# A change to a kernel

A Trainium2 kernel in raw Bass. Each change is traced through the code before it is run; then its result is given, and at the end why.

## The inputs

From the reference program:

~~~python
D_MODEL = 1024
BATCH = 1
SEQ = 256
DEPTH = 2
GRID_W = 64
CTX_LEN = 256
HEAD_DIM = 64
ATTN_SCALE = HEAD_DIM ** -0.5
NA_HEADS = 8
NA_WIDTH = NA_HEADS * HEAD_DIM
WIN_ROWS = 8
WIN_COLS = 16
QCOL_BLK = 16
KCOL_BAND = QCOL_BLK + WIN_COLS
POOL_WINDOWS = (2, 4, 8, 16)
POOL_GROUPS = 4
POOL_GW = 128
POOL_WIDTH = POOL_GROUPS * POOL_GW
SWA_HEADS = 8
SWA_KV_HEADS = 2
SWA_GROUP = SWA_HEADS // SWA_KV_HEADS
SWA_WIDTH = SWA_HEADS * HEAD_DIM
SWA_KV_WIDTH = SWA_KV_HEADS * HEAD_DIM
SWA_WINDOW = 128
SWA_BLK = 128
ROPE_THETA = 10000.0
ROPE_AXIS_DIM = HEAD_DIM // 2
N_BRANCHES = 3
BRANCH_W = 512
IN_DIM = 3 * NA_WIDTH + POOL_WIDTH + SWA_WIDTH + 2 * SWA_KV_WIDTH + N_BRANCHES * D_MODEL
N_GROUPS = 4
EXP_PER_GROUP = 8
N_EXPERTS = N_GROUPS * EXP_PER_GROUP
TOP_K = 2
D_EXPERT = 512
MOE_BLK = 128
N_MOD = 6
NORM_EPS = 1e-6
NEG_INF = -1e30
kernel_name = 'hybrid_natten_pool_swa_hmoe_dit'
_drawn_inputs = setup_inputs
def setup_inputs(seed: int = 0) -> dict:
    key = jax.random.key(seed)
    ks = jax.random.split(key, 23)
    f32 = jnp.float32
    def nrm(k, shape, std):
        return jax.random.normal(k, shape, f32) * std
    D = D_MODEL
    return {
        'x': nrm(ks[0], (BATCH, SEQ, D), 1.0),
        'c': nrm(ks[1], (BATCH, D), 1.0),
        'ctx': nrm(ks[2], (BATCH, CTX_LEN, D), 1.0),
        'c_ctx': nrm(ks[3], (D,), 1.0),
        'w_mod': nrm(ks[4], (DEPTH, D, N_MOD * D), D ** -0.5),
        'b_mod': nrm(ks[5], (DEPTH, N_MOD * D), 0.02),
        'norm1_g': 1.0 + nrm(ks[6], (DEPTH, D), 0.02),
        'norm2_g': 1.0 + nrm(ks[7], (DEPTH, D), 0.02),
        'w_in': nrm(ks[8], (DEPTH, D, IN_DIM), D ** -0.5),
        'rpb_a': nrm(ks[9], (DEPTH, NA_HEADS, 2 * WIN_ROWS - 1, 2 * WIN_COLS - 1), 0.5),
        'w_pool': nrm(ks[10], (DEPTH, POOL_GROUPS, POOL_GW, POOL_GW), POOL_GW ** -0.5),
        'pool_scale': 1.0 + nrm(ks[11], (DEPTH, POOL_WIDTH), 0.1),
        'sink_c': nrm(ks[12], (DEPTH, SWA_HEADS), 1.0),
        'w_branch': nrm(ks[13], (DEPTH, N_BRANCHES, BRANCH_W, D), BRANCH_W ** -0.5),
        'w_out': nrm(ks[14], (DEPTH, D, D), D ** -0.5),
        'w_router_group': nrm(ks[15], (DEPTH, D, N_GROUPS), D ** -0.5),
        'b_router_group': nrm(ks[16], (DEPTH, N_GROUPS), 0.01),
        'w_router_expert': nrm(ks[17], (DEPTH, D, N_EXPERTS), D ** -0.5),
        'b_router_expert': nrm(ks[18], (DEPTH, N_EXPERTS), 0.01),
        'w_exp_gate': nrm(ks[19], (DEPTH, N_EXPERTS, D, D_EXPERT), D ** -0.5),
        'w_exp_up': nrm(ks[20], (DEPTH, N_EXPERTS, D, D_EXPERT), D ** -0.5),
        'w_exp_down': nrm(ks[21], (DEPTH, N_EXPERTS, D_EXPERT, D), D_EXPERT ** -0.5),
        'final_g': 1.0 + nrm(ks[22], (D,), 0.02),
    }
def setup_inputs(seed=0):
    import zlib
    import numpy as np
    out = dict(_drawn_inputs(seed))
    spreads = {}
    factors = {'sink_c': 8.0, 'b_router_expert': 4.341, 'final_g': 8.031, 'b_router_group': 2.904}
    for name, (base, spread) in spreads.items():
        noise = np.random.default_rng([zlib.crc32(name.encode()), seed]).standard_normal(out[name].shape)
        drawn = base * np.exp(spread * noise) if base else spread * noise
        out[name] = jnp.asarray(drawn.astype(out[name].dtype))
    for name, factor in factors.items():
        out[name] = (out[name] * factor).astype(out[name].dtype)
    return out
~~~

## The kernel

This version passes the check below. Parts that the changes do not touch are left out, as marked.

~~~python
from contextlib import ExitStack
import concourse.bass as bass
from concourse import mybir
F32 = mybir.dt.float32
F32R = mybir.dt.float32r
BF16 = mybir.dt.bfloat16
I32 = mybir.dt.int32
U32 = mybir.dt.uint32
ALU = mybir.AluOpType
ACT = mybir.ActivationFunctionType
AX = mybir.AxisListType.X
P = 128
D = 1024
KC = D // P
SEQ = 256
NTOK = 2 * SEQ
DEPTH = 2
HD = 64
SBUF_TOP = 229344
HEADS = 8
ROWS, GW = 4, 64
SCALE = HD ** -0.5
IN_TILES = 5888 // P
COLS = {"aq": 0, "ak": 4, "av": 8, "u": 12, "cq": 16, "ck": 20, "cv": 21, "g": 22}
N_MOD = 6
MB = 384
MOD_BLOCKS, MBC = N_MOD * D // MB, MB // P
FIRST_MODS = -(-2 * D // MB)
EPS = 1e-6
NEG = -1e30
RPB_REPEATS = GW + 1
NG, EPG = 4, 8
NE = NG * EPG
FE = 512
BLK = 64
HALF = BLK // 2
LATENT, CONTEXT = slice(0, SEQ), slice(SEQ, NTOK)
CONST_COLS = {"ident": 128, "rot": 128, "mean": 128, "cos": 256, "sin": 256, "colok": 64, "colneg": 64,
# ... lines 39 to 43 left out
NCONST = _at
class Signal:
    def __init__(self, sem, counts):
        self.sem, self.counts, self.n, self.seen = sem, counts, 0, {}
    def tick(self, *step, by=1):
        self.n += by
        self.seen[step] = self.n
        return by
    def at(self, *step):
        return self.counts[step] if self.counts else 1
def mixer_jobs(l):
# ... lines 55 to 93 left out
    if both:
        jobs += [("ys", 0, 3)] + [("ys", 1, k) for k in range(4)]
    return jobs
def hybrid_block(nc, t, out, counts=None):
    signals = {}
    y_rows = nc.dram_tensor("y_rows", (3 * NTOK + BLK, D), F32).ap()
    w_branch = t["w_branch"].rearrange("l b k n -> l (b k) n")
    ctx = ExitStack()
    with ctx:
        def sb(name, shape, dt=F32):
            return ctx.enter_context(nc.sbuf_tensor(name, shape, dt))
        def signal(name):
            s = Signal(ctx.enter_context(nc.semaphore(name)), counts and counts[name])
            signals[name] = s
            return s
        def placed(name, shape, at, dt=F32):
            return nc.alloc_sbuf_tensor_at(name, shape, dt, offset=at)
        MOE_AT = SBUF_TOP - 96 * 1024
        ARENA_AT = MOE_AT - 46 * 1024
        HT_AT = ARENA_AT - 4 * KC * NTOK
        WS_AT = HT_AT - 3 * 4 * D
        xt = sb("xt", [P, KC, NTOK])
        ht = placed("ht", [P, KC, NTOK], HT_AT)
        arena = placed("arena", [P, 46 * 256], ARENA_AT)
        moe = placed("moe", [P, 96 * 256], MOE_AT)
        ws = placed("ws", [P, 3, 8, P], WS_AT)
        aux = sb("aux", [P, 4, 512])
        mrow = sb("mrow", [P, 512])
        ident, rot, mean_w = sb("ident", [P, P]), sb("rot", [P, P]), sb("mean_w", [P, P])
        cos, sin = sb("cos", [P, SEQ]), sb("sin", [P, SEQ])
        colok, colneg = sb("colok", [P, GW]), sb("colneg", [P, GW])
        edge = sb("edge", [P, 4, 16])
# ... lines 126 to 142 left out
        ps = ctx.enter_context(nc.psum_tensor("ps", [P, 8, 512], F32))
        def part(base, kib, size, *dims, dt=F32):
            v = base[:, int(kib * 256):int((kib + size) * 256)]
            if dt is not F32:
                v = v.bitcast(dt)
            if len(dims) == 2:
                v = v.rearrange("p (a b) -> p a b", b=dims[1])
            if len(dims) == 3:
                v = v.rearrange("p (a b c) -> p a b c", b=dims[1], c=dims[2])
            return v
# ... lines 153 to 162 left out
        ysb = [part(arena, 40 + 2 * i, 2) for i in range(3)]
        sq_tile = [part(arena, 32 + 4 * i, 4, KC, P) for i in range(2)]
        yg = [[part(arena, 16 + 8 * i + 4 * k, 4) for k in range(2)] for i in range(2)]
        act_g = [aux[:, i, 0:256] for i in range(3)]
        r = part(arena, 16, 8)
        place1 = part(arena, 33, 1)[:, 0:4 * (NE + 2)].rearrange("p (t e) -> p t e", t=4)
        wgu = [moe[:, 48 * 256 * i:(48 * i + 32) * 256].rearrange("p (k g n) -> p k g n", k=KC, g=2) for i in range(2)]
        wd = [part(moe, 48 * i + 32, 16, 4, D) for i in range(2)]
        mw = [part(moe, 12 * i, 12, KC, MB) for i in range(2)]
        w_hi = placed("w_hi", [P, 2, KC, P], MOE_AT + 24 * 1024, F32R)
        w_lo = placed("w_lo", [P, 3, KC, P], WS_AT, F32R)
        ys_hi = placed("ys_hi", [P, 12, NTOK], MOE_AT, F32R)
        ys_lo = [placed(f"y{b}_lo", [P, 4, NTOK], ARENA_AT + kib * 1024, F32R) for b, kib in enumerate((0, 24, 32))]
        ht_hi = placed("ht_hi", [P, KC, NTOK], MOE_AT + 32 * 1024, F32R)
        ht_lo = placed("ht_lo", [P, KC, NTOK], HT_AT, F32R)
        mt_hi = placed("mt_hi", [P, KC, NTOK], MOE_AT + 48 * 1024, F32R)
        mt_lo = placed("mt_lo", [P, KC, NTOK], ARENA_AT + 8 * 1024, F32R)
# ... lines 180 to 189 left out
        aux_flat = aux[:, :, :].rearrange("p a b -> p (a b)")
        pad = [aux_flat[:, i * 544:(i + 1) * 544].rearrange("p (s n) -> p s n", s=2) for i in range(2)]
        bias = [aux[:, i, :].rearrange("p (q r k) -> p q r k", q=2, r=ROWS) for i in range(4)]
        tile_bank, score_bank = [ps[:, i, :] for i in range(2)], ps[:, 2:4, :]
        prob_bank = ps[:, 4:6, :].rearrange("p b (k q) -> p (b k) q", q=SEQ)
        pv_bank, misc = ps[:, 6, :], ps[:, 7, :]
        names = """ident_in mean_in consts_in rows_in_done vecs_in router_in swa_in wst0 wst1 wst2 mwt0 mwt1 bias0 bias1 bias2
            bias3 gu_in0 gu_in1 wd_in0 wd_in1 y_saved0 y_saved1 yo_saved yt_saved yg_got0 yg_got1 out_saved
            in_turned in_copied prep vec_ready cond_silu cond_turned cond_cols sq_done mean_done rstd_sqrt
            rstd_done norm_mul norm_add h_hi h_lo w_hi_set w_lo_set mt_hi_set mt_lo_set vt_done vt_copied
            tile_done tile_copied rope_done rope_out qk_done max_done exp_done scaled pt_done pt_copied_d
            pt_copied_a pv_done pv_copied modp_done modp_copied modt_done mod_summed mod_ready pooled
            pool_done pool_copied bias_ready gate_done gate_tanh ys_hi_set ys_lo_set branches_ab branch_done
            merged out_done added dchain achain pchain logits_t logits_copied logits_done hturn_done
            hrow_copied r_exp r_onehot r_pos r_exp_done routed pick_set picko_set dest_set xt_done xt_copied
            gu_done silu_done hid_done0 hid_done1 hidt_done hidt_copied down_done0 down_done1 y_copied0
            y_copied1 xto_done xto_copied guo_done siluo_done hido_done hidto_done hidto_copied downo_done
            yo_copied comb_half comb comb_turned comb_added fin_scaled fin_turned fin_copied""".split()
        g = {n: signal(n) for n in names}
        ws_in = [g[f"wst{i}"] for i in range(3)]
        mw_in = [g[f"mwt{i}"] for i in range(2)]
        bias_in = [g[f"bias{i}"] for i in range(4)]
        gu_in, wd_in = [g["gu_in0"], g["gu_in1"]], [g["wd_in0"], g["wd_in1"]]
        y_saved = [g["y_saved0"], g["y_saved1"]]
        yg_got = [g["yg_got0"], g["yg_got1"]]
        hid_done, down_done = [g["hid_done0"], g["hid_done1"]], [g["down_done0"], g["down_done1"]]
        y_copied = [g["y_copied0"], g["y_copied1"]]
        def width(l):
            return NTOK if l == 0 else SEQ
        def streams(l):
            return [(0, LATENT), (1, CONTEXT)] if l == 0 else [(0, LATENT)]
        def kt_of(kind, h):
            return (ck[HD * (h % 2):HD * (h % 2) + HD, h // 4, :] if kind == "c"
                    else ak[HD * (h % 2):HD * (h % 2) + HD, h // 2, :])
        def q_of(kind):
            return cq if kind == "c" else aq
        def v_of(kind, h, tile):
            return (cv[:, tile, HD * (h // 4):HD * (h // 4) + HD] if kind == "c"
                    else av[:, tile, HD * h:HD * h + HD])
        def stream_items(l):
            items, now, later = [], [], []
            for j in mixer_jobs(l):
                if j[0] == "qk":
                    items += now
                    now, later = later, []
                if j[0] == "tile":
                    a = COLS[j[1]] + j[2]
                    items.append((t["w_in"][l, :, a * P:(a + 1) * P].rearrange("(k p) n -> p k n", p=P), 8, j))
                    items += now
                    now = []
                if j[0] == "pool":
                    items.append((t["w_pool"][l].rearrange("g c e -> c g e"), 4, j))
                if j[0] == "modp":
                    later.append((None, 0, j))
            items += now + later
            for n in range(KC):
                a = COLS["g"] + 16 + n
                items.append((t["w_in"][l, :, a * P:(a + 1) * P].rearrange("(k p) n -> p k n", p=P), 8, ("g2", n)))
                for b0, m in ((0, 8), (8, 4)):
                    items.append((w_branch[l, b0 * P:(b0 + m) * P, n * P:(n + 1) * P].rearrange("(k p) n -> p k n", p=P),
                                  m, ("wb", b0, n)))
            for n in range(KC):
                items.append((t["w_out"][l, :, n * P:(n + 1) * P].rearrange("(k p) n -> p k n", p=P), 8, ("wo", n)))
            return items
        def plan_banks():
            order = [("in", c) for c in range(KC)]
            for l in range(DEPTH):
                for j in mixer_jobs(l):
                    if j[0] == "tile":
                        order.append((l,) + j[1:])
                    if j[0] == "pool":
                        order += [(l, "pool", gr) for gr in range(4)]
                order += [(l, "g2", n) for n in range(KC)] + [(l, "wo", n) for n in range(KC)]
            return {step: i % 2 for i, step in enumerate(order)}
        tile_banks = plan_banks()
        ws_slots, split_order = {}, []
        for l in range(DEPTH):
            for _, _, j in stream_items(l):
                if j[0] != "modp":
                    ws_slots[(l, j)] = len(ws_slots) % 3
                if j[0] in ("tile", "g2", "wo") or (j[0] == "wb" and l == 0):
                    split_order.append((l, j))
        split_at = {item: i for i, item in enumerate(split_order)}
        def ws_release(l, job):
            if job[0] == "tile":
                return g["tile_done"], (l, job[1], job[2])
            if job[0] == "pool":
                return g["pool_done"], (l, 3)
            if job[0] == "g2":
                return g["gate_done"], (l, job[1])
            if job[0] == "wb" and job[1] == 0 and l == 0:
                return g["branches_ab"], (l, job[2])
            if job[0] == "wb":
                return g["branch_done"], (l, job[2])
            return g["out_done"], (l, job[1])
        block = ctx.enter_context(nc.Block())
        @block.sync
        def _(sp):
            def const(name, dst):
                a, b = CONST_AT[name]
                sp.dma_start(dst, t["consts"][:, a:b]).then_inc(g["consts_in"].sem, g["consts_in"].tick(name, by=16))
            for i, (src, c) in enumerate((("x", 0), ("ctx", 2))):
                sp.dma_start(rows_in[:, c:c + 2, :], t[src][0].rearrange("(t p) d -> p t d", p=P)) \
                    .then_inc(g["rows_in_done"].sem, g["rows_in_done"].tick(i, by=16))
            a, b = CONST_AT["ident"]
            sp.dma_start(ident[:, :], t["consts"][:, a:b]).then_inc(g["ident_in"].sem, g["ident_in"].tick(by=16))
            a, b = CONST_AT["mean"]
            sp.dma_start(mean_w[:, :], t["consts"][:, a:b]).then_inc(g["mean_in"].sem, g["mean_in"].tick(by=16))
            sp.dma_start(vec_rows[0:96, 0, :], t["b_mod"].rearrange("l (a p) -> (l a) p", p=P)) \
                .then_inc(g["vecs_in"].sem, g["vecs_in"].tick(0, by=16))
            for i, (name, n) in enumerate((("norm1_g", 16), ("norm2_g", 16), ("final_g", 8), ("pool_scale", 8))):
                src = t[name].rearrange("(a p) -> a p", p=P) if name == "final_g" else t[name].rearrange("l (a p) -> (l a) p", p=P)
                at = (0, 16, 32, 40)[i]
                sp.dma_start(vec_rows[at:at + n, 1, :], src).then_inc(g["vecs_in"].sem, g["vecs_in"].tick(1 + i, by=16))
            sp.dma_start(cond_rows[0:1, :], t["c"]).then_inc(g["vecs_in"].sem, g["vecs_in"].tick(5, by=16))
            sp.dma_start(cond_rows[1:2, :], t["c_ctx"].rearrange("(a d) -> a d", a=1)) \
                .then_inc(g["vecs_in"].sem, g["vecs_in"].tick(6, by=16))
            sp.dma_start(sink[:, :, :].rearrange("p l h -> p (l h)"),
                         t["sink_c"].rearrange("l h -> (l h)").partition_broadcast(P)) \
                .then_inc(g["vecs_in"].sem, g["vecs_in"].tick(7, by=16))
            mods = []
            def load_mod(l, n):
                i = len(mods)
                mods.append((l, n))
                if i >= 2:
                    sp.wait_ge(g["modp_done"].sem, g["modp_done"].at(*mods[i - 2]))
                sp.dma_start(mw[i % 2], t["w_mod"][l, :, n * MB:(n + 1) * MB].rearrange("(k p) n -> p k n", p=P)) \
                    .then_inc(mw_in[i % 2].sem, mw_in[i % 2].tick(l, n, by=16))
            def load_expert(e_src, slot, pieces=range(6)):
                for i in pieces:
                    if i < 4:
                        ks = slice(4 * (i // 2), 4 * (i // 2) + 4)
                        w = (t["w_exp_gate"], t["w_exp_up"])[i % 2]
                        sp.dma_start(wgu[slot][:, ks, i % 2, :], e_src(w).rearrange("(k p) n -> p k n", p=P)[:, ks, :]) \
                            .then_inc(gu_in[slot].sem, 16)
                    else:
                        ks = slice(2 * (i - 4), 2 * (i - 4) + 2)
                        sp.dma_start(wd[slot][:, ks, :], e_src(t["w_exp_down"]).rearrange("(k p) n -> p k n", p=P)[:, ks, :]) \
                            .then_inc(wd_in[slot].sem, 16)
            for n in range(FIRST_MODS):
                load_mod(0, n)
            for name, dst in (("rot", rot), ("cos", cos), ("sin", sin), ("colok", colok),
                              ("colneg", colneg), ("small", small), ("slots1", slots1)):
                const(name, dst[:, :])
            const("edge", edge[:, :, :].rearrange("p a b -> p (a b)"))
            const("tri", arena[:, 0:P])
            held = []
            for l in range(DEPTH):
                for src, m, job in stream_items(l):
                    if job[0] == "modp":
                        load_mod(job[1], job[2])
                    else:
                        slot = len(held) % 3
                        if len(held) >= 3:
                            last, step = held[-3]
                            sp.wait_ge(last.sem, last.at(*step))
                        sp.dma_start(ws[:, slot, 0:m, :], src).then_inc(ws_in[slot].sem, ws_in[slot].tick(l, job, by=16))
                        held.append(ws_release(l, job))
                sp.wait_ge(g["out_done"].sem, g["out_done"].at(l, KC - 1))
                load_expert(lambda w: w[l, 0], 0)
                load_expert(lambda w: w[l, 1], 1)
                with sp.Fori(1, NE // 2) as i:
                    for slot in range(2):
                        def source(w):
                            return w[l, bass.ds(2 * i + slot, 1)].rearrange("a k n -> (a k) n")
                        sp.wait_ge(g["hidt_done"].sem, NE * l + 2 * i + slot - 1)
                        load_expert(source, slot, range(4))
                        sp.wait_ge(down_done[slot].sem, 16 * l + i)
                        load_expert(source, slot, range(4, 6))
            sp.wait_ge(g["fin_copied"].sem, g["fin_copied"].at(1))
            sp.wait_ge(g["prep"].sem, g["prep"].at("fin", 1))
            sp.dma_start(out[0].rearrange("(t p) d -> p t d", p=P), hr[:, 0:2, :]) \
                .then_inc(g["out_saved"].sem, g["out_saved"].tick(0, by=16))
            sp.wait_ge(g["out_saved"].sem, 16)
        @block.tensor
        def _(pe):
            free = {}
            def claim(bank):
                if bank in free:
                    s, step = free.pop(bank)
                    pe.wait_ge(s.sem, s.at(*step))
            def next_tile_bank(*step):
                claim(tile_banks[step])
                return tile_banks[step]
            def product(l, job, bank, cols, hi, lo, ready=None, rows=range(KC), hi_at=0):
                slot, w = ws_slots[(l, job)], w_hi[:, split_at[(l, job)] % 2]
                pe.wait_ge(g["w_lo_set"].sem, g["w_lo_set"].at(l, job))
                for i, k in enumerate(rows):
                    if ready:
                        pe.wait_ge(g[ready].sem, g[ready].at(l, k))
                    a_hi, a_lo = hi[:, hi_at + i, 0:cols], lo[:, i, 0:cols]
                    pe.matmul(ps[:, bank, 0:cols], w[:, k, :], a_hi, start=(i == 0), stop=False)
                    pe.matmul(ps[:, bank, 0:cols], w[:, k, :], a_lo, start=False, stop=False)
                    mm = pe.matmul(ps[:, bank, 0:cols], w_lo[:, slot, k, :], a_hi, start=False, stop=(k == rows[-1]))
                return mm
            def weights(l, job):
                slot = ws_slots[(l, job)]
                pe.wait_ge(ws_in[slot].sem, ws_in[slot].at(l, job))
                return ws[:, slot]
            pe.wait_ge(g["ident_in"].sem, 16)
            pe.wait_ge(g["rows_in_done"].sem, 32)
            for c in range(KC):
                bank = next_tile_bank("in", c)
# ... lines 393 to 395 left out
                free[bank] = (g["prep"], ("xt", c)) if c % 2 else (g["in_copied"], (c,))
            pe.wait_ge(g["vecs_in"].sem, 16 * 8)
            pe.transpose(misc[:, 0:96], vec_rows[0:96, 0, :], ident[0:96, 0:96])
            pe.transpose(misc[:, 96:144], vec_rows[0:48, 1, :], ident[0:48, 0:48])
# ... lines 400 to 406 left out
            def modp(l, n):
                i = n_mod[0]
                n_mod[0] += 1
                claim(7)
                pe.wait_ge(mw_in[i % 2].sem, mw_in[i % 2].at(l, n))
                for k in range(KC):
                    q = k % 4
                    mm = pe.matmul(misc[32 * q:32 * q + 32, 0:MB], cond[:, k, :], mw[i % 2][:, k, :], start=(k < 4), stop=(k >= 4))
                mm.then_inc(g["modp_done"].sem, g["modp_done"].tick(l, n))
                free[7] = (g["modp_copied"], (l, n))
            def modt(l, n):
                claim(7)
                for q in range(MBC):
                    mm = pe.transpose(misc[:, q * P:(q + 1) * P], mrow[:, q * P:(q + 1) * P], ident[:, :])
                mm.then_inc(g["modt_done"].sem, g["modt_done"].tick(l, n))
                free[7] = (g["mod_summed"], (l, n))
            def mean(l, which, c):
                w = width(l) if which != "n1" else NTOK
                if c == 0:
                    claim(6)
                pe.wait_ge(g["sq_done"].sem, g["sq_done"].at(l, which, c))
                pe.matmul(pv_bank[:, 0:w], mean_w[:, :], sq[c % 3][:, 0:w], start=(c == 0), stop=(c == KC - 1)) \
                    .then_inc(g["mean_done"].sem, g["mean_done"].tick(l, which, c))
                if c == KC - 1:
                    free[6] = (g["rstd_sqrt"], (l, which))
            pe.wait_ge(g["mean_in"].sem, 16)
            for c in range(KC):
                mean(0, "n1", c)
# ... lines 435 to 437 left out
            for l in range(DEPTH):
                w_all = width(l)
                if l == 0:
                    pe.wait_ge(g["consts_in"].sem, g["consts_in"].at("tri"))
                for j in mixer_jobs(l):
                    if j[0] == "tile":
# ... lines 444 to 537 left out
                    bank = next_tile_bank(l, "g2", n)
# ... lines 539 to 562 left out
                    bank = next_tile_bank(l, "wo", n)
# ... lines 564 to 569 left out
                mean(l, "n2", KC - 1)
                pe.wait_ge(g["router_in"].sem, g["router_in"].at(l, 3))
                claim(6)
                for k in range(KC):
# ... lines 574 to 602 left out
                def pick_x(dst_bank, picks, sem, chunks=range(KC)):
                    for c in chunks:
                        for tile in range(nt):
                            mm = pe.matmul(ps[:, dst_bank, c * BLK:(c + 1) * BLK], hr[:, tile, c * P:(c + 1) * P], picks[:, tile, :],
                                           start=(tile == 0), stop=(tile == nt - 1))
                    if chunks[-1] == KC - 1:
                        mm.then_inc(sem, 1)
                def gate_up(bank, xs, w, sem):
                    for k in range(KC):
                        for j in range(2):
                            mm = pe.matmul(ps[BLK * j:BLK * j + BLK, bank, :].rearrange("p (g n) -> p g n", g=2), xs[:, k, :],
                                           w[:, k, :, 256 * j:256 * j + 256], start=(k == 0), stop=(k == KC - 1))
                    mm.then_inc(sem, 1)
                def turn_h(bank, src, sem):
                    for c in range(2):
                        mm = pe.transpose(ps[:, bank, c * P:(c + 1) * P], src[:, c * P:(c + 1) * P], ident[:, :])
                    mm.then_inc(sem, 1)
                def down(bank, src, w, sem):
                    for k in range(4):
                        for j in range(2):
                            mm = pe.matmul(ps[BLK * j:BLK * j + BLK, bank, :], src[:, k % 2, BLK * (k // 2):BLK * (k // 2) + BLK],
                                           w[:, k, 512 * j:512 * j + 512], start=(k == 0), stop=(k == 3))
                    mm.then_inc(sem, 1)
# ... lines 626 to 666 left out
                def mean_tile(tile):
                    if tile == 0:
                        claim(6)
                    pe.wait_ge(g["sq_done"].sem, g["sq_done"].at(*after, tile))
                    for c in range(KC):
                        mm = pe.matmul(pv_bank[:, tile * P:(tile + 1) * P], mean_w[:, :], sq_tile[tile % 2][:, c, :],
                                       start=(c == 0), stop=(c == KC - 1))
                    mm.then_inc(g["mean_done"].sem, g["mean_done"].tick(*after, tile))
# ... lines 675 to 698 left out
        def _(act):
            def chain(ins):
                ins.then_inc(g["achain"].sem, g["achain"].tick())
                act.wait_ge(g["achain"].sem, g["achain"].n)
            for c in range(1, KC, 2):
                act.wait_ge(g["in_turned"].sem, g["in_turned"].at(c))
                nc.scalar.activation(xt[:, c, :], tile_bank[c % 2], ACT.Copy).then_inc(g["prep"].sem, g["prep"].tick("xt", c))
            act.wait_ge(g["vecs_in"].sem, 16 * 8)
            nc.scalar.activation(cond_rows[0:2, :], cond_rows[0:2, :], ACT.Silu).then_inc(g["cond_silu"].sem, g["cond_silu"].tick(0))
            def modp_copy(l, n):
                act.wait_ge(g["modp_done"].sem, g["modp_done"].at(l, n))
                prev = (l, n - 1) if n else (l - 1, MOD_BLOCKS - 1)
                if prev[0] >= 0:
                    act.wait_ge(g["modt_done"].sem, g["modt_done"].at(*prev))
                nc.scalar.activation(mrow[:, 0:MB], misc[:, 0:MB], ACT.Copy).then_inc(g["modp_copied"].sem, g["modp_copied"].tick(l, n))
            def squares(l, which):
                w = width(l) if which != "n1" else NTOK
# ... lines 716 to 726 left out
                root(l, which, KC - 1)
            def root(l, which, last):
                w = width(l) if which != "n1" else NTOK
                act.wait_ge(g["mean_done"].sem, g["mean_done"].at(l, which, last))
                nc.scalar.activation(rs[:, 0:w], pv_bank[:, 0:w], ACT.Sqrt, bias=eps[:, 0:1]) \
                    .then_inc(g["rstd_sqrt"].sem, g["rstd_sqrt"].tick(l, which))
            def round_weights(l, job, ahead=2):
                i = split_at[(l, job)] + ahead
                if i < len(split_order) and split_order[i][0] == l and (l == 0 or split_order[i][1] != ("g2", 1) or job[0] == "g2"):
                    round_item(i)
            def round_item(i):
                item = split_order[i]
                slot = ws_slots[item]
                act.wait_ge(ws_in[slot].sem, ws_in[slot].at(*item))
                if i >= 2:
                    last, step = ws_release(*split_order[i - 2])
                    act.wait_ge(last.sem, last.at(*step))
                m = 4 if item[1][:2] == ("wb", 8) else KC
                nc.scalar.activation(w_hi[:, i % 2, 0:m], ws[:, slot, 0:m, :], ACT.Copy) \
                    .then_inc(g["w_hi_set"].sem, g["w_hi_set"].tick(*item))
            def shift(l, which, first):
                for c in range(KC):
                    act.wait_ge(g["norm_mul"].sem, g["norm_mul"].at(l, which, c))
                    both = streams(0) if which == "n1" else streams(l)
                    for s, cols in both:
                        ins = nc.scalar.activation(ht[:, c, cols], ht[:, c, cols], ACT.Identity,
                                                   bias=modv[:, l, s, first + c:first + c + 1])
                    ins.then_inc(g["norm_add"].sem, g["norm_add"].tick(l, which, c))
                    if which == "n1":
                        act.wait_ge(g["norm_add"].sem, g["norm_add"].at(l, which, c))
                        nc.scalar.activation(ht_hi[:, c, :], ht[:, c, :], ACT.Copy) \
                            .then_inc(g["h_hi"].sem, g["h_hi"].tick(l, c))
            for l in range(DEPTH):
# ... lines 760 to 847 left out
                def round_merged(n):
                    act.wait_ge(g["merged"].sem, g["merged"].at(l, n))
                    nc.scalar.activation(mt_hi[:, n, 0:w_all], mt[:, n, 0:w_all], ACT.Copy) \
                        .then_inc(g["mt_hi_set"].sem, g["mt_hi_set"].tick(l, n))
# ... lines 852 to 855 left out
                    nc.scalar.activation(aux[:, n % 2, 0:w_all], ps[:, tile_banks[(l, "g2", n)], 0:w_all], ACT.Tanh, scale=0.5) \
# ... lines 857 to 881 left out
                for step in range(2):
                    act.wait_ge(g["r_exp"].sem, g["r_exp"].at(l, "in", step))
                    buf = r[:, 256:256 + 4 * nt] if step == 0 else r[:, 288:288 + nt]
                    nc.scalar.activation(buf, buf, ACT.Exp).then_inc(g["r_exp_done"].sem, g["r_exp_done"].tick(l, step))
                act.wait_ge(g["routed"].sem, g["routed"].at(l))
                nb = w_all // BLK
                def save_rows(src, row, signal, first=0, rows=BLK):
                    for j in range(2):
                        at = BLK * j + first
                        act.dma_start(y_rows[bass.ds(row, rows), j * 512:(j + 1) * 512], src[at:at + rows, :]) \
                            .then_inc(signal.sem, 16)
# ... lines 893 to 945 left out
                def square_tile(tile):
                    act.wait_ge(g["comb_added"].sem, g["comb_added"].at(l, tile))
                    if tile >= 2:
                        act.wait_ge(g["mean_done"].sem, g["mean_done"].at(*after, tile - 2))
                    nc.scalar.activation(sq_tile[tile % 2], xt[:, :, tile * P:(tile + 1) * P], ACT.Square) \
                        .then_inc(g["sq_done"].sem, g["sq_done"].tick(*after, tile))
# ... lines 952 to 966 left out
        def _(dve):
            v = nc.vector
            def chain(ins):
                ins.then_inc(g["dchain"].sem, g["dchain"].tick())
                dve.wait_ge(g["dchain"].sem, g["dchain"].n)
# ... lines 972 to 981 left out
            def mod_sum(l, n):
                dve.wait_ge(g["modt_done"].sem, g["modt_done"].at(l, n))
                cols = slice(MBC * n, MBC * n + MBC)
                v.tensor_reduce(modv[:, l, :, cols], misc[:, 0:MB].rearrange("p (q j r) -> p r q j", q=MBC, j=4)[:, 0:2], AX, ALU.add) \
                    .then_inc(g["mod_summed"].sem, g["mod_summed"].tick(l, n))
                dve.wait_ge(g["mod_summed"].sem, g["mod_summed"].at(l, n))
                bm = colv[:, 48 * l + MBC * n:48 * l + MBC * n + MBC].unsqueeze(1).broadcast_to([P, 2, MBC])
                v.tensor_tensor(modv[:, l, :, cols], modv[:, l, :, cols], bm, ALU.add) \
                    .then_inc(g["mod_ready"].sem, g["mod_ready"].tick(l, n))
            def leave_weights(l, job, ahead=2):
                i = split_at[(l, job)] + ahead
                if i < len(split_order) and split_order[i][0] == l and (l == 0 or split_order[i][1] != ("g2", 1) or job[0] == "g2"):
                    leave_item(i)
            def leave_item(i):
                item = split_order[i]
                dve.wait_ge(g["w_hi_set"].sem, g["w_hi_set"].at(*item))
                m = 4 if item[1][:2] == ("wb", 8) else KC
                v.tensor_tensor(w_lo[:, ws_slots[item], 0:m], ws[:, ws_slots[item], 0:m, :], w_hi[:, i % 2, 0:m].bitcast(F32),
                                ALU.subtract).then_inc(g["w_lo_set"].sem, g["w_lo_set"].tick(*item))
            def gains(l, norm):
                dve.wait_ge(g["mod_ready"].sem, g["mod_ready"].at(l, (MOD_BLOCKS if l or norm else FIRST_MODS) - 1))
                first = KC * (1 + 3 * norm)
                for s in range(2):
                    ins = v.scalar_tensor_tensor(gain[:, norm, s, :], modv[:, l, s, first:first + KC], 1.0,
                                                 colv[:, 96 + 16 * norm + KC * l:96 + 16 * norm + KC * (l + 1)], ALU.add, ALU.mult)
                if norm:
                    chain(v.tensor_scalar(half_gate[:, :, :], modv[:, l, :, 2 * KC:3 * KC], 0.5, None, ALU.mult))
                else:
                    chain(ins)
            def reciprocal_rms(l, which):
                w = width(l) if which != "n1" else NTOK
                dve.wait_ge(g["rstd_sqrt"].sem, g["rstd_sqrt"].at(l, which))
                v.reciprocal(rs[:, 0:w], rs[:, 0:w]).then_inc(g["rstd_done"].sem, g["rstd_done"].tick(l, which))
                dve.wait_ge(g["rstd_done"].sem, g["rstd_done"].at(l, which))
            def leave_h(l, c):
                dve.wait_ge(g["h_hi"].sem, g["h_hi"].at(l, c))
                v.tensor_tensor(ht_lo[:, c, :], ht[:, c, :], ht_hi[:, c, :].bitcast(F32), ALU.subtract) \
                    .then_inc(g["h_lo"].sem, g["h_lo"].tick(l, c))
# ... lines 1020 to 1038 left out
            for l in range(DEPTH):
# ... lines 1040 to 1047 left out
                if l == 0:
                    dve.wait_ge(g["consts_in"].sem, g["consts_in"].at("tri"))
                    chain(v.tensor_copy(tri_b[:, :], arena[:, 0:P]))
                last_tr = {}
                for j in mixer_jobs(l):
# ... lines 1053 to 1071 left out
                    elif j[0] == "qk":
# ... lines 1073 to 1076 left out
                        if s == "x" and h == 0:
                            if kind == "c":
                                dve.wait_ge(g["swa_in"].sem, g["swa_in"].at(l))
                                dve.wait_ge(g["rope_out"].sem, g["rope_out"].at(l, "cq", 3))
                        if kind == "a" and s == "x":
# ... lines 1082 to 1126 left out
                def leave_merged(n):
                    dve.wait_ge(g["mt_hi_set"].sem, g["mt_hi_set"].at(l, n))
                    v.tensor_tensor(mt_lo[:, n, 0:w_all], mt[:, n, 0:w_all], mt_hi[:, n, 0:w_all].bitcast(F32), ALU.subtract) \
                        .then_inc(g["mt_lo_set"].sem, g["mt_lo_set"].tick(l, n))
# ... lines 1131 to 1156 left out
                        ins = v.scalar_tensor_tensor(xt[:, n, cols], ps[:, tile_banks[(l, "wo", n)], cols], half_gate[:, s, n:n + 1],
                                                     xt[:, n, cols], ALU.mult, ALU.add)
# ... lines 1159 to 1165 left out
                def tmp(at, *dims):
                    a = r[:, at:at + dims[0] * (dims[1] if len(dims) > 1 else 1)]
                    return a.rearrange("p (a b) -> p a b", b=dims[1]) if len(dims) > 1 else a
                def spread(a, m):
                    return a.unsqueeze(2).broadcast_to([P, nt, m])
# ... lines 1171 to 1185 left out
                down4, down8 = small[:, 0:4], small[:, 4:12]
                dve.wait_ge(g["router_in"].sem, g["router_in"].at(l, 3))
                chain(v.tensor_tensor(lg, misc[:, 0:64 * nt].rearrange("p (t n) -> p t n", n=64)[:, :, 0:36],
                                      br[:, :].unsqueeze(1).broadcast_to([P, nt, 36]), ALU.add))
                def top_one_hot(values, best, score, order, top, out, m):
                    chain(v.tensor_reduce(best, values, AX, ALU.max))
                    chain(v.tensor_tensor(score, values, spread(best, m), ALU.is_ge))
                    chain(v.tensor_tensor(score, score, order.unsqueeze(1).broadcast_to([P, nt, m]), ALU.mult))
                    chain(v.tensor_reduce(top, score, AX, ALU.max))
                    chain(v.tensor_tensor(out, score, spread(top, m), ALU.is_equal))
# ... lines 1196 to 1220 left out
                def set_pick(i, e, first, signal):
                    v.tensor_tensor(pick[i][:, 0:nt, :], place1[:, 0:nt, bass.ds(e, 1)].broadcast_to([P, nt, BLK]),
                                    slots1[:, bass.ds(first, BLK)].unsqueeze(1).broadcast_to([P, nt, BLK]), ALU.is_equal) \
                        .then_inc(signal.sem, 1)
# ... lines 1225 to 1277 left out
                def add_tile(tile):
                    cols, s = slice(tile * P, (tile + 1) * P), tile // 2
                    dve.wait_ge(g["comb_turned"].sem, g["comb_turned"].at(l, tile))
                    for c in range(KC):
                        ins = v.scalar_tensor_tensor(xt[:, c, cols], ps[:, 2 + 2 * (tile % 2) + c // 4, (c % 4) * P:(c % 4 + 1) * P],
                                                     modv[:, l, s, 5 * KC + c:5 * KC + c + 1], xt[:, c, cols], ALU.mult, ALU.add)
                    ins.then_inc(g["comb_added"].sem, g["comb_added"].tick(l, tile))
# ... lines 1285 to 1298 left out
        def _(pool):
            q = nc.gpsimd
            def chain(ins):
                ins.then_inc(g["pchain"].sem, g["pchain"].tick())
                pool.wait_ge(g["pchain"].sem, g["pchain"].n)
            for l in range(DEPTH):
# ... lines 1305 to 1308 left out
                for i, (dst, src) in enumerate((
# ... lines 1310 to 1312 left out
                        (br[:, NG:], t["b_router_expert"][l].partition_broadcast(P)))):
                    pool.dma_start(dst, src).then_inc(g["router_in"].sem, g["router_in"].tick(l, i, by=16))
                pool.wait_ge(g["norm_mul"].sem, g["norm_mul"].at(l, "n1", KC - 1))
                a, b = CONST_AT["swa"]
                pool.dma_start(aux[:, 3, :], t["consts"][:, a:b]).then_inc(g["swa_in"].sem, g["swa_in"].tick(l, by=16))
                ns = w_all // SEQ
                uv = u.rearrange("p g (s n) -> p g s n", n=SEQ)
# ... lines 1320 to 1373 left out
def constants():
    import numpy as np
    c = np.zeros((P, NCONST), np.float32)
    def put(name, a):
        lo, hi = CONST_AT[name]
        a = np.asarray(a, np.float32).reshape(P, -1)
        c[:, lo:lo + a.shape[1]] = a
    p = np.arange(P)
    put("ident", np.eye(P))
    rot = np.zeros((P, P))
    for m in range(P):
        rot[m + 16 if m % 32 < 16 else m - 16, m] = -1.0 if m % 32 < 16 else 1.0
    put("rot", rot)
    put("mean", np.full((P, P), 1.0 / D))
    tok = np.arange(SEQ)
    inv = (np.float32(10000.0) ** (-np.arange(0, 32, 2, dtype=np.float32) / np.float32(32))).astype(np.float32)
    where = np.where((p % 64 < 32)[:, None], (tok // GW)[None, :], (tok % GW)[None, :]).astype(np.float32)
    ang = where * inv[p % 16][:, None]
    put("cos", np.cos(ang))
    put("sin", np.sin(ang))
    col = np.arange(GW)
    start = np.clip(col - 8, 0, GW - 16)
    ok = (col[None, :] >= start[:, None]) & (col[None, :] < start[:, None] + 16)
    ok = np.concatenate([ok, ok])
    put("colok", ok)
    put("colneg", np.where(ok, 0.0, NEG))
    edge = np.ones((4, 16))
    for g in range(4):
        w = 2 << g
        for i in range(8):
            edge[g, i] = w / min(w, i + w // 2)
            edge[g, 8 + i] = w / min(w, 8 - i + w // 2)
    put("edge", np.broadcast_to(edge.reshape(1, 64), (P, 64)))
    small = np.zeros((P, 32))
    small[:, 0:4] = 4 - np.arange(4)
    small[:, 4:12] = 8 - np.arange(8)
    put("small", small)
    key = np.arange(SEQ)
    put("swa", np.stack([np.where(np.abs(key[None, :] - (128 * q + p)[:, None]) <= 128, 0.0, NEG) for q in range(2)], 1))
    put("tri", p[:, None] < p[None, :])
    put("slots1", np.broadcast_to(1 + np.arange(512), (P, 512)))
    return c
_INS = ["x", "c", "ctx", "c_ctx", "w_mod", "b_mod", "norm1_g", "norm2_g", "w_in", "rpb_a", "w_pool", "pool_scale",
        "sink_c", "w_branch", "w_out", "w_router_group", "b_router_group", "w_router_expert", "b_router_expert",
        "w_exp_gate", "w_exp_up", "w_exp_down", "final_g"]
def kernel(**inputs):
    import numpy as _np
    import concourse.bacc as _bacc
    from concourse import mybir as _mybir
    from concourse.bass_utils import run_bass_kernel_spmd as _run
    arrays = {f"in_{n}_dram": _np.ascontiguousarray(inputs[n]) for n in _INS}
    arrays["in_rpb_a_dram"] = _np.tile(inputs["rpb_a"], (1, 1, 1, RPB_REPEATS))
    arrays["in_consts_dram"] = constants()
    def build(counts):
        nc = _bacc.Bacc("TRN2", target_bir_lowering=False, num_devices=1)
        t = {n[3:-5]: nc.dram_tensor(n, a.shape, _mybir.dt.from_np(a.dtype), kind="ExternalInput").ap() for n, a in arrays.items()}
        out = nc.dram_tensor("out_0_dram", (1, SEQ, D), F32, kind="ExternalOutput").ap()
        return nc, hybrid_block(nc, t, out, counts)
    _, counts = build(None)
    nc, _ = build(counts)
    r = _run(nc, [arrays], core_ids=[0])
    return r.results[0]["out_0_dram"]
~~~

## The check

Each version is built for the chip and then run in the instruction-level simulator with its race detector on. The run must end, and the outputs must be finite and agree with the reference within bounds. A version can fail by a data race, a semaphore race, a deadlock, NaN or inf, wrong values, a read of memory that it has not written, or a refusal by the build. The simulator fills memory that was never written with NaN and refuses most reads of bytes that still belong to an earlier tile. The race detector takes semaphore waits and drains, with what follows from them, as order. Queue order serves between TensorE's matmuls and transposes, except in the row-tile case below; on another engine it does not order a compute instruction's write after an earlier compute instruction's read, whatever the distance. It also counts as data races, when nothing orders them, two engines on one PSUM bank and 32-partition quadrant, reads included; two matmuls from different row tiles of one tiling mode into one bank and quadrant; and two Pool instructions in which different Q7 cores both read or both write the same 16 partitions, the cores being counted from each operand's start partition. A wait on an engine's compute instruction covers its earlier compute instructions. Most reads of SBUF or PSUM bytes last written under another tensor's name are refused, padding included.

## Change 1, to the kernel above

~~~diff
--- before.py
+++ after.py
@@ -26,6 +26,7 @@
 MB = 384
 MOD_BLOCKS, MBC = N_MOD * D // MB, MB // P
 FIRST_MODS = -(-2 * D // MB)
+WEIGHT_SLOTS = 6
 EPS = 1e-6
 NEG = -1e30
 RPB_REPEATS = GW + 1
@@ -111,12 +112,12 @@
         MOE_AT = SBUF_TOP - 96 * 1024
         ARENA_AT = MOE_AT - 46 * 1024
         HT_AT = ARENA_AT - 4 * KC * NTOK
-        WS_AT = HT_AT - 3 * 4 * D
+        WS_AT = HT_AT - WEIGHT_SLOTS * 4 * D
         xt = sb("xt", [P, KC, NTOK])
         ht = placed("ht", [P, KC, NTOK], HT_AT)
         arena = placed("arena", [P, 46 * 256], ARENA_AT)
         moe = placed("moe", [P, 96 * 256], MOE_AT)
-        ws = placed("ws", [P, 3, 8, P], WS_AT)
+        ws = placed("ws", [P, WEIGHT_SLOTS, 8, P], WS_AT)
         aux = sb("aux", [P, 4, 512])
         mrow = sb("mrow", [P, 512])
         ident, rot, mean_w = sb("ident", [P, P]), sb("rot", [P, P]), sb("mean_w", [P, P])
@@ -170,7 +171,7 @@
         wd = [part(moe, 48 * i + 32, 16, 4, D) for i in range(2)]
         mw = [part(moe, 12 * i, 12, KC, MB) for i in range(2)]
         w_hi = placed("w_hi", [P, 2, KC, P], MOE_AT + 24 * 1024, F32R)
-        w_lo = placed("w_lo", [P, 3, KC, P], WS_AT, F32R)
+        w_lo = placed("w_lo", [P, WEIGHT_SLOTS, KC, P], WS_AT, F32R)
         ys_hi = placed("ys_hi", [P, 12, NTOK], MOE_AT, F32R)
         ys_lo = [placed(f"y{b}_lo", [P, 4, NTOK], ARENA_AT + kib * 1024, F32R) for b, kib in enumerate((0, 24, 32))]
         ht_hi = placed("ht_hi", [P, KC, NTOK], MOE_AT + 32 * 1024, F32R)
@@ -193,7 +194,7 @@
         tile_bank, score_bank = [ps[:, i, :] for i in range(2)], ps[:, 2:4, :]
         prob_bank = ps[:, 4:6, :].rearrange("p b (k q) -> p (b k) q", q=SEQ)
         pv_bank, misc = ps[:, 6, :], ps[:, 7, :]
-        names = """ident_in mean_in consts_in rows_in_done vecs_in router_in swa_in wst0 wst1 wst2 mwt0 mwt1 bias0 bias1 bias2
+        names = """ident_in mean_in consts_in rows_in_done vecs_in router_in swa_in wst0 wst1 wst2 wst3 wst4 wst5 mwt0 mwt1 bias0 bias1 bias2
             bias3 gu_in0 gu_in1 wd_in0 wd_in1 y_saved0 y_saved1 yo_saved yt_saved yg_got0 yg_got1 out_saved
             in_turned in_copied prep vec_ready cond_silu cond_turned cond_cols sq_done mean_done rstd_sqrt
             rstd_done norm_mul norm_add h_hi h_lo w_hi_set w_lo_set mt_hi_set mt_lo_set vt_done vt_copied
@@ -206,7 +207,7 @@
             y_copied1 xto_done xto_copied guo_done siluo_done hido_done hidto_done hidto_copied downo_done
             yo_copied comb_half comb comb_turned comb_added fin_scaled fin_turned fin_copied""".split()
         g = {n: signal(n) for n in names}
-        ws_in = [g[f"wst{i}"] for i in range(3)]
+        ws_in = [g[f"wst{i}"] for i in range(WEIGHT_SLOTS)]
         mw_in = [g[f"mwt{i}"] for i in range(2)]
         bias_in = [g[f"bias{i}"] for i in range(4)]
         gu_in, wd_in = [g["gu_in0"], g["gu_in1"]], [g["wd_in0"], g["wd_in1"]]
@@ -266,7 +267,7 @@
         for l in range(DEPTH):
             for _, _, j in stream_items(l):
                 if j[0] != "modp":
-                    ws_slots[(l, j)] = len(ws_slots) % 3
+                    ws_slots[(l, j)] = len(ws_slots) % WEIGHT_SLOTS
                 if j[0] in ("tile", "g2", "wo") or (j[0] == "wb" and l == 0):
                     split_order.append((l, j))
         split_at = {item: i for i, item in enumerate(split_order)}
@@ -339,9 +340,9 @@
                     if job[0] == "modp":
                         load_mod(job[1], job[2])
                     else:
-                        slot = len(held) % 3
-                        if len(held) >= 3:
-                            last, step = held[-3]
+                        slot = len(held) % WEIGHT_SLOTS
+                        if len(held) >= WEIGHT_SLOTS:
+                            last, step = held[-WEIGHT_SLOTS]
                             sp.wait_ge(last.sem, last.at(*step))
                         sp.dma_start(ws[:, slot, 0:m, :], src).then_inc(ws_in[slot].sem, ws_in[slot].tick(l, job, by=16))
                         held.append(ws_release(l, job))
~~~

### Trace

1. The hunks in order.
 - `WEIGHT_SLOTS = 6`: a new constant.
 - `WS_AT = HT_AT - WEIGHT_SLOTS * 4 * D`, `ws` `[P, 6, 8, P]`: the weight ring grows from 12 KiB to 24 KiB per partition, downward in SBUF.
 - `w_lo` `[P, 6, KC, P]`: the F32R alias of the same bytes.
 - `names`: semaphores `wst3 wst4 wst5` are added.
 - `ws_in`: six signals instead of three.
 - `ws_slots[...] = len(ws_slots) % WEIGHT_SLOTS`: the slot index used by PE, ACT and DVE.
 - SP loop: slot `len(held) % 6`, with the wait on `held[-6]` instead of `held[-3]`.

2. Addresses. `MOE_AT` = 229344 - 98304 = 131040. `ARENA_AT` = 131040 - 47104 = 83936. `HT_AT` = 83936 - 16384 = 67552. `WS_AT` moves from 55264 to 67552 - 24576 = 42976. The ring ends at 42976 + 6*4096 = 67552, exactly at `ht`, so nothing above moves.

 Does the lower region still fit? Printed `sb` tensors: `xt` 16384, `aux` 8192, `mrow` 2048, three 128-column squares 1536, `cos`/`sin` 2048, `colok`/`colneg` 512, `edge` 256. That is 30976 bytes, leaving 12000 below the new ring. Lines 126 to 142 hold the remaining allocations and are left out, so a total cannot be formed. The uses seen of `slots1`, `small`, `modv`, `colv` and `cond` need about 2048, 128, 768, 576 and 1024 bytes if they live there. This stays an open risk, without a printed line that shows an overflow.

3. Do slots agree across engines? SP counts `held`, appended once for each non-modp item. `ws_slots` grows once for each non-modp item over the same `stream_items(l)` sequence for both layers. Item 0 takes slot 0, item 5 slot 5, item 6 slot 0 on both sides. The dictionary keys `(l, j)` must be distinct for the lengths to match, and the ring of three rested on that same property. The last item of layer 0 and the first of layer 1 continue the one count, since neither list is reset. `ws_in[slot].tick(l, job)` and `ws_in[slot].at(l, job)` use the same slot, so the counts meet.

4. Can a load overwrite a slot in use? Item 6 waits for `held[0]`, the `ws_release` of item 0. For a tile that is `tile_done`. PE's `product` waits on `w_lo_set` and reads `w_lo[:, slot]`; the release follows the product. DVE writes `w_lo` after `w_hi_set`, and ACT sets that after reading `ws`. So the release covers ACT's read, DVE's in-place write and PE's read.

 A middle trip: item n takes slot n % 6 after the release of n - 6. At the layer border the first six items of layer 1 wait on `out_done` for `("wo", 2)` to `("wo", 7)`. SP has already passed `g["out_done"].at(l, KC - 1)`, so those are met. The last six items of layer 1 are wo items, each waiting on the item six before it, a g2, wb or wo release.

5. Semaphore sharing. Could two DMAs in flight on one `wst` let an early +1 satisfy a wait? The Trainium skill's DMA page warns that two DMAs sharing one semaphore may fill each other's count. Here item n + 6 on that slot is issued only after the release of n, whose consumers had waited for the full count through `act.wait_ge(ws_in[slot].sem, ...)` or `weights`. At most one is in flight per signal.

6. `w_lo` and `ws` are two names on the same bytes. Are new slots 3 to 5 read under the right name before being written? `round_item` and `leave_item` read `ws[:, ws_slots[item]]`, filled by the DMA under `ws`. `product` reads `w_lo[:, slot, k, :]` after `leave_item` wrote it under `w_lo`. For `("wb", 8, n)`, `m = 4` bounds both ACT and DVE, and the DMA fills 4. Pool items and layer 1 `wb` items enter no split, so they must be read as `ws`; the `weights` helper returns that. All are F32/F32R of the same size, so slot strides match: 8*128*4 = 4096 in both.

7. The weakened wait also loses indirect order. Previously a consumer of item n knew that n - 3 had been released. Does a writer depend on it? `w_hi[:, i % 2]` has only two slots, but `round_item` waits explicitly on `ws_release(*split_order[i - 2])`. The `w_hi` buffer therefore does not lean on the ring. `w_lo` writes are protected by the chain release, DMA, `ws_in`, `w_hi_set`.

8. SP now reaches later DMAs sooner. `load_mod` writes `mw` at `MOE_AT`, bytes shared with `ys_hi` and `wgu[0]`. It keeps its own wait `modp_done.at(*mods[i - 2])`, so the two `mw` slots stay guarded.

 Could a modp load in layer 1 now land on layer 0 expert weights still in use? `gains(1, 0)` waits for `mod_ready` at block 15 of layer 1 before layer 1's norm, while PE reaches `mixer_jobs(1)` tiles after it. Layer 1 modulation thus must be computed earlier, in the layer 0 jobs; `mixer_jobs` is partly left out, but a modp there would block the passing version. Expert loads keep `out_done(l, 7)`, `hidt_done` and `down_done`.

9. Could a deeper ring deadlock? The SP order of DMAs is unchanged, and each ring wait is on a strictly earlier release. ACT's look-ahead of two asks for item i + 2, whose load now needs the item six before instead of three. No edge is added. The initial burst issues more transfers on the same queue, which only delays.

10. Semaphores. The list in `names` is twelve lines of roughly ten to fifteen, under 200 with three added, below the 256 on the core, of which some are reserved.

11. New operand legality: slot offsets are multiples of 4096 bytes, on 128 partitions, with engine roles unchanged. `WS_AT` = 42976 divides by 32, so start alignment holds for F32 and F32R.

12. Weighing. The riskiest new access is the refill DMA into slot n % 6, closed by `last, step = held[-WEIGHT_SLOTS]` with its `sp.wait_ge`. The remaining doubt is the unprinted low SBUF allocations against 42976; a refusal or overlap there is possible but not shown. The printed lines point to a pass.

Verdict before the run: it passes the check (chance of passing: 77 in 100).

### Result

The version failed with a data race.

~~~text
RaceCondition: Single-core race (core 0)
WRITE(ws_52) without proper synchronization with prior op READ(ident) which is PE instruction #94, but this WRITE is only synchronized with PE instructions through #91. The current op is SDMA packets on HWDGE queue of SP (qSPDynamicHW) engines 0,1,2,3,4,5,6,7,8,9,10,11,12,13,14,15 (#27 on engine 0).
Prior Instruction I-682 :  PE Matmult out=[dt.float32@ps_set+3840:[[4096, 128], [1, 128]]] in=[dt.float32@ident_set:[[128, 128], [1, 128]], dt.float32@mrow_set+256:[[512, 128], [1, 128]]] start_tensor_calc=True stop_tensor_calc=True is_transpose=True tile_size=(128, 128) tile_position=(0, 0)  update:S[modt_done]++1
Current Instruction I-97 :  SP DMACopy out=[dt.float32@ws_52_set:[[6144, 128], [128, 8], [1, 128]]] in=[dt.float32@in_w_in_dram_set+2560:[[5888, 128], [753664, 8], [1, 128]]] queue=qSPDynamicHW mode=Copy oob_is_err=True cce_op=AluOpType.bypass single_packet=False ant_dge_precooked=True  update:S[wst0]+=16
~~~

## Why change 1 failed

Another version passed the same check. Against the failing version (the hunks that bear on the fault; 6 others are left out):

~~~diff
--- before.py
+++ after.py
@@ -27,6 +27,7 @@
 MOD_BLOCKS, MBC = N_MOD * D // MB, MB // P
 FIRST_MODS = -(-2 * D // MB)
 WEIGHT_SLOTS = 6
+DMA_SCRATCH = 4096
 EPS = 1e-6
 NEG = -1e30
 RPB_REPEATS = GW + 1
@@ -1416,17 +1414,31 @@
     return c
 _INS = ["x", "c", "ctx", "c_ctx", "w_mod", "b_mod", "norm1_g", "norm2_g", "w_in", "rpb_a", "w_pool", "pool_scale",
         "sink_c", "w_branch", "w_out", "w_router_group", "b_router_group", "w_router_expert", "b_router_expert",
-        "w_exp_gate", "w_exp_up", "w_exp_down", "final_g"]
+        "w_exp_gate_up", "w_exp_down", "final_g"]
+def tiled(name, inputs):
+    import numpy as np
+    if name == "w_exp_gate_up":
+        gate, up = (np.asarray(inputs[n]).reshape(DEPTH, NE, KC, P, 2, 256) for n in ("w_exp_gate", "w_exp_up"))
+        return np.stack([gate, up], 5).transpose(0, 1, 3, 2, 4, 5, 6).reshape(DEPTH, NE, P, KC, 2 * FE)
+    a = np.asarray(inputs[name])
+    if name == "w_exp_down":
+        return a.reshape(DEPTH, NE, 4, P, D).transpose(0, 1, 3, 2, 4)
+    if name == "w_pool":
+        return a.transpose(0, 2, 1, 3)
+    if name in ("w_in", "w_branch", "w_out", "w_mod"):
+        n = MB if name == "w_mod" else P
+        return a.reshape(DEPTH, -1, P, a.shape[-1] // n, n).transpose(0, 3, 2, 1, 4)
+    return a
 def kernel(**inputs):
     import numpy as _np
     import concourse.bacc as _bacc
     from concourse import mybir as _mybir
     from concourse.bass_utils import run_bass_kernel_spmd as _run
-    arrays = {f"in_{n}_dram": _np.ascontiguousarray(inputs[n]) for n in _INS}
+    arrays = {f"in_{n}_dram": _np.ascontiguousarray(tiled(n, inputs)) for n in _INS}
     arrays["in_rpb_a_dram"] = _np.tile(inputs["rpb_a"], (1, 1, 1, RPB_REPEATS))
     arrays["in_consts_dram"] = constants()
     def build(counts):
-        nc = _bacc.Bacc("TRN2", target_bir_lowering=False, num_devices=1)
+        nc = _bacc.Bacc("TRN2", target_bir_lowering=False, num_devices=1, dynamic_dma_scratch_size=DMA_SCRATCH)
         t = {n[3:-5]: nc.dram_tensor(n, a.shape, _mybir.dt.from_np(a.dtype), kind="ExternalInput").ap() for n, a in arrays.items()}
         out = nc.dram_tensor("out_0_dram", (1, SEQ, D), F32, kind="ExternalOutput").ap()
         return nc, hybrid_block(nc, t, out, counts)
~~~

The enlarged ring lies on top of `ident`. `WS_AT = HT_AT - WEIGHT_SLOTS * 4 * D` is 42976. The `sb` tensors appear to start above a 16 KiB DMA scratch: the Trainium skill's SBUF page gives that carveout per partition. `moe` reaches `SBUF_TOP` = 229344, 32 bytes below 224 KiB, so the scratch must lie low. From about 16384, `xt` ends near 32768, `aux` near 40960, `mrow` near 43008 and `ident` near 43520. Slot 0 covers 42976 to 47072, hence `ident` whole. The build accepted the overlap.

The first ring load, likely the reported DMA on `wst0`, passes no `held` wait, so nothing orders it after PE's transpose with `ident` in `modt`. SP had only reached PE #91 (likely through a `modp_done` wait), and the read is #94.

The rule, from the message: a write needs order after an earlier read of the same bytes. The repair's `DMA_SCRATCH = 4096`, passed as `dynamic_dma_scratch_size`, moves the `sb` tensors down 12288 bytes, exactly the ring's growth. That restores the passing kernel's gap and cures the fault.

A chip would be harmed: weights would replace the identity matrix, and even an ordered write would ruin later transposes (not run).

The trace in hindsight. Step 2 went wrong. It summed the printed `sb` tensors as if they began at address 0: "That is 30976 bytes, leaving 12000 below the new ring." The 16384-byte scratch was never added, though the Trainium skill's SBUF page states it and `SBUF_TOP = 229344` leaves no room for it at the top. The printed tensors alone end at about 16384 + 30976 = 47360, which is more than 4000 above 42976. No unseen allocation was needed to show the overlap, so "without a printed line that shows an overflow" was false, and the guesses about `modv` or `cond` were beside the point.

Step 4 asked only whether a load overwrites ring slots, not other tensors under the new addresses; the first six loads carry no ring wait. Step 10's "ten to fifteen" names a line is off: the first line now holds 18. Step 12 treated the overlap as unprinted doubt. The slot and semaphore counts of steps 3 and 5 are not what failed.

To carry over. When a buffer placed by hand grows downward, add the allocator's tensors from their true start, DMA scratch included, and compare the end with the new address. A build that accepts the placement does not show that it is free.
